# A change to a kernel

A Trainium2 kernel in Tile for eight cores. Each change is traced through the code before it is run; then its result is given, and at the end why.

## The inputs

From the reference program:

~~~python
D_MODEL = 2048
BATCH = 1
SEQ = 256
DEPTH = 2
GRID_W = 64
N_MIXERS = 2
N_SSM_LAYERS = (DEPTH + N_MIXERS - 1) // N_MIXERS
N_NA_LAYERS = DEPTH // N_MIXERS
EXPAND = 2
SSM_D_INNER = EXPAND * D_MODEL
SSM_HEAD_DIM = 64
SSM_HEADS = SSM_D_INNER // SSM_HEAD_DIM
SSM_GROUPS = 8
SSM_STATE = 128
SSM_CONV_W = 7
SSM_CHUNK = 128
SSM_CONV_DIM = SSM_D_INNER + 2 * SSM_GROUPS * SSM_STATE
SSM_IN_DIM = SSM_D_INNER + SSM_CONV_DIM + 2 * SSM_HEADS
NA_D_INNER = EXPAND * D_MODEL
NA_HEAD_DIM = 128
NA_HEADS = NA_D_INNER // NA_HEAD_DIM
NA_WIN_H = 8
NA_WIN_W = 16
NA_IN_DIM = 4 * NA_D_INNER
NORM_EPS = 1e-5
DT_MIN = 1e-3
DT_MAX = 1e-1
kernel_name = "bidir_ssd_natten_hybrid"
_drawn_inputs = setup_float32
def setup_float32(seed: int = 0) -> dict:
    key = jax.random.key(0)
    ks = jax.random.split(key, 16)
    f32 = jnp.float32
    NS, NN = N_SSM_LAYERS, N_NA_LAYERS
    x = jax.random.normal(ks[0], (BATCH, SEQ, D_MODEL), f32)
    norm_w = 1.0 + 0.02 * jax.random.normal(ks[1], (DEPTH, D_MODEL), f32)
    ssm_w_in = jax.random.normal(ks[2], (NS, D_MODEL, SSM_IN_DIM), f32) * D_MODEL ** -0.5
    ssm_conv_w = jax.random.normal(ks[3], (NS, SSM_CONV_W, SSM_CONV_DIM), f32) * SSM_CONV_W ** -0.5
    ssm_conv_b = 0.02 * jax.random.normal(ks[4], (NS, SSM_CONV_DIM), f32)
    dt0 = jnp.exp(jax.random.uniform(ks[5], (NS, 2, SSM_HEADS), f32,
                                     np.log(DT_MIN), np.log(DT_MAX)))
    ssm_dt_bias = dt0 + jnp.log(-jnp.expm1(-dt0))
    ssm_A_log = jnp.log(jax.random.uniform(ks[6], (NS, 2, SSM_HEADS), f32, 1.0, 16.0))
    ssm_D = 1.0 + 0.1 * jax.random.normal(ks[7], (NS, SSM_HEADS), f32)
    ssm_norm_w = 1.0 + 0.02 * jax.random.normal(ks[8], (NS, SSM_D_INNER), f32)
    ssm_w_out = jax.random.normal(ks[9], (NS, SSM_D_INNER, D_MODEL), f32) * SSM_D_INNER ** -0.5
    na_w_in = jax.random.normal(ks[10], (NN, D_MODEL, NA_IN_DIM), f32) * D_MODEL ** -0.5
    na_rpb = 0.1 * jax.random.normal(ks[11], (NN, NA_HEADS, 2 * NA_WIN_H - 1, 2 * NA_WIN_W - 1), f32)
    na_w_out = jax.random.normal(ks[12], (NN, NA_D_INNER, D_MODEL), f32) * NA_D_INNER ** -0.5
    final_norm_w = 1.0 + 0.02 * jax.random.normal(ks[13], (D_MODEL,), f32)
    return {"x": x, "norm_w": norm_w, "ssm_w_in": ssm_w_in, "ssm_conv_w": ssm_conv_w,
            "ssm_conv_b": ssm_conv_b, "ssm_dt_bias": ssm_dt_bias, "ssm_A_log": ssm_A_log,
            "ssm_D": ssm_D, "ssm_norm_w": ssm_norm_w, "ssm_w_out": ssm_w_out,
            "na_w_in": na_w_in, "na_rpb": na_rpb, "na_w_out": na_w_out,
            "final_norm_w": final_norm_w}
def setup_float32(seed=0):
    import zlib
    import numpy as np
    out = dict(_drawn_inputs(seed))
    spreads = {}
    factors = {}
    for name, (base, spread) in spreads.items():
        noise = np.random.default_rng([zlib.crc32(name.encode()), seed]).standard_normal(out[name].shape)
        drawn = base * np.exp(spread * noise) if base else spread * noise
        out[name] = __import__('jax').numpy.asarray(drawn.astype(out[name].dtype))
    for name, factor in factors.items():
        out[name] = (out[name] * factor).astype(out[name].dtype)
    return out
def setup_inputs():
    return {k: jnp.asarray(v).astype(jnp.bfloat16) for k, v in setup_float32(0).items()}
~~~

## The kernel

This version passes the check below. Parts that the changes do not touch are left out, as marked.

~~~python
import numpy as np
import ml_dtypes
from concourse import mybir, bass
F32 = mybir.dt.float32
BF = mybir.dt.bfloat16
ALU = mybir.AluOpType
ACT = mybir.ActivationFunctionType
AX = mybir.AxisListType
EPE, EACT, EDVE, ESP = (
    mybir.EngineType.PE,
    mybir.EngineType.Activation,
    mybir.EngineType.DVE,
    mybir.EngineType.SP,
)
GROUPS = [list(range(8))]
RN2 = 2048.0**0.5
SHARD8 = ("core_a", "core_b", "hbm")
def input_shard_spec():
    return {
        "ssm_w_out": (None, None, SHARD8),
        "na_w_out": (None, None, SHARD8),
        "na_rpb": (None, SHARD8, None, None),
    }
# ... lines 24 to 39 stand in the diff
    x = ins["x"][0]
    w1 = ins["ssm_w_in"][0].rearrange("(k p) c -> p k c", p=128)
# ... lines 42 to 50 stand in the diff
        tc.sbuf_pool(name="act", bufs=1) as act,
        tc.sbuf_pool(name="wrk", bufs=2) as wrk,
        tc.psum_pool(name="ps", bufs=1) as ps,
        tc.tile_pool(name="dram", bufs=1, space=bass.MemoryType.DRAM) as dram,
        tc.manual_schedule(engines={EPE, EACT, EDVE, ESP}),
    ):
        def psum(shape, dt, name, tag="mm"):
            return ps.tile(shape, dt, name=name, tag=tag, bufs=4 if tag == "mm" else 2)
        def wk(shape, dt, name, tag=None, bufs=2):
            return wrk.tile(shape, dt, name=name, tag=tag or name, bufs=bufs)
        wu = cst.tile([128, 512], BF, name="wu")
        DVE.memset(wu[:], 0.0)
        x_sb = act.tile([128, 2, 2048], BF, name="x_sb", tag="y8", bufs=2)
        xr = x.rearrange("(c p) d -> p c d", p=128)
        wx = wts.tile([128, 16, 512], BF, name="wx", tag="w", bufs=5)
        XP = [(0, 2), (2, 4), (4, 8), (8, 12), (12, 16)]
        WP = [(0, 2), (2, 4), (4, 6), (6, 8), (8, 12), (12, 16)]
        def load_x(q, eng):
            a, b = XP[q]
            eng.dma_start(out=x_sb[:, :, a * 128 : b * 128], in_=xr[:, :, a * 128 : b * 128])
        def load_wx(q):
            a, b = WP[q]
            SP.dma_start(out=wx[:, a:b, :], in_=w1[:, a:b, ds(pid * 512 + 4096, 512)])
        load_x(0, SC)
        idt = cst.tile([128, 128], BF, name="idt")
        SC.dma_start(out=idt[:], in_=t_cb[:, 0:128])
        ident = idt[:]
        rows = cst.tile([16, 128], BF, name="rows")
        SC.dma_start(out=rows[:], in_=ins["norm_w"][0].rearrange("(a b) -> a b", b=128))
        load_x(1, SC)
        pid = nc.partition_id()
        load_wx(0)
        load_wx(1)
        load_x(2, SP)
        load_wx(2)
        load_x(3, SP)
        load_wx(3)
        load_wx(4)
        load_x(4, SP)
        load_wx(5)
        wdt = wts.tile([128, 16, 2, 8], BF, name="wdt")
        for q in range(2):
# ... lines 93 to 100 stand in the diff
        for q in range(4):
            SP.dma_start(out=wz[:, 4 * q : 4 * q + 4, :], in_=w1[:, 4 * q : 4 * q + 4, ds(pid * 512, 512)])
        crow = cst.tile([8, 768], BF, name="crow")
        cw = ins["ssm_conv_w"][0]
        cbv = ins["ssm_conv_b"]
        PL.dma_start(out=crow[0:7, 0:512], in_=cw[:, ds(pid * 512, 512)])
        PL.dma_start(
            out=crow[0:7, 512:768].rearrange("p (q c) -> p q c", q=2),
            in_=cw[:, 4096:6144].rearrange("i (q c) -> i q c", q=2)[:, :, ds(pid * 128, 128)],
        )
        PL.dma_start(out=crow[7:8, 0:512], in_=cbv[:, ds(pid * 512, 512)])
        PL.dma_start(
            out=crow[7:8, 512:768].rearrange("p (q c) -> p q c", q=2),
            in_=cbv[:, 4096:6144].rearrange("i (q c) -> i q c", q=2)[:, :, ds(pid * 128, 128)],
        )
        dtbias = cst.tile([128, 2, 8], BF, name="dtbias")
# ... lines 117 to 135 stand in the diff
        wo1 = wts.tile([128, 8, 4, 256], BF, name="wo1", tag="w", bufs=5)
        w1o = ins["ssm_w_out"][0].rearrange("(r t p) c -> p r t c", p=128, t=4)
        for r in range(4):
            SP.dma_start(out=wo1[:, 2 * r : 2 * r + 2], in_=w1o[:, 2 * r : 2 * r + 2])
        SC.preload_act_table_set("natural_log_exp_and_others")
        def warm(n, name):
            p = psum([128, 512], F32, f"warm{name}", tag="aux")
            for i in range(n):
                PE.matmul(p[:], wu[:, 0:128], wu[:], start=(i == 0), stop=(i == n - 1))
        warm(5, "a")
        pads = []
        for idx in range(6):
            pad = act.tile([128, 262], BF, name=f"pad{idx}")
            PL.memset(pad[:, 0:3], 0.0)
            PL.memset(pad[:, 259:262], 0.0)
            pads.append(pad)
        hp = cst.tile([128, 2], F32, name="hp")
        PL.memset(hp[:], -0.5)
        def rs_from_parts(parts, n, name):
            w = parts.shape[1]
            k = int(np.prod(parts.shape[2:]))
            ss = wk([128, w], F32, name + "_ss", bufs=1)
            jk = wk(list(parts.shape), F32, name + "_jk", bufs=1)
            for c in range(w):
                SC.activation(jk[:, c], parts[:, c], ACT.Copy, bias=n * 1e-5 / k, accum_out=ss[:, c : c + 1])
            r = act.tile([128, w], F32, name=name)
            PL.tensor_tensor(r[:], ss[:], hp[:, 0:w], ALU.pow)
            return r
        def bcast(dst, dsth, r, name):
            n = r.shape[1]
            hl = wk([128, 2, n], BF, name + "_hl", bufs=1)
            DVE.tensor_copy(hl[:, 0], r[:])
            DVE.tensor_tensor(hl[:, 1], r[:], hl[:, 0], ALU.subtract)
            p = psum([128, n * 128], F32, name + "_ps", tag="aux")
            for i in range(2):
                for c in range(n):
                    PE.matmul(
                        p[:, c * 128 : (c + 1) * 128],
                        hl[:, i, c : c + 1].to_broadcast([128, 128]),
                        ident,
# ... lines 176 to 178 left out
            SC.activation(dst, p[:], ACT.Copy)
            if dsth is not None:
                SC.activation(dsth, p[:], ACT.Copy, scale=0.5)
        cols = cst.tile([128, 22], F32, name="cols")
        ccol = cst.tile([128, 6, 8], F32, name="ccol")
        pt0 = psum([128, 16], BF, "pt_rows0", tag="aux")
        PE.transpose(pt0[:], rows[:], ident[0:16, 0:16])
        DVE.tensor_scalar(cols[:, 0:16], pt0[:], RN2, None, ALU.mult)
        uT = act.tile([128, 16, 256], BF, name="uT", tag="u8", bufs=1)
        ss0p = wk([128, 2, 5], F32, "ss0p", bufs=1)
        def xtrans(q):
            a, b = XP[q]
            pq = psum([128, b - a, 256], BF, f"pxT{q}", tag="tp")
            for kt in range(a, b):
                for c in range(2):
                    PE.transpose(
                        pq[:, kt - a, c * 128 : (c + 1) * 128], x_sb[:, c, kt * 128 : (kt + 1) * 128], ident
                    )
            for kt in range(a, b):
                DVE.tensor_scalar(uT[:, kt, :], pq[:, kt - a, :], cols[:, kt : kt + 1], None, ALU.mult)
            for c in range(2):
                junk = wk([128, 512], BF, "junk", "jb", 1)
# ... lines 201 to 206 left out
        pxs = [psum([128, 2, 256], F32, f"px{t}") for t in range(2)]
        px = [pxs[t // 2][:, t % 2, :] for t in range(4)]
        rs0b = act.tile([128, 256], F32, name="rs0b")
        def xproj(lo, hi, ts=range(4)):
            for kt in range(lo, hi):
                for t in ts:
                    PE.matmul(
                        px[t],
# ... lines 215 to 220 left out
        def diag(idx, eng):
            dg = act.tile([128, 7, 128], BF, name=f"dg{idx}", tag="dg", bufs=4)
            if eng is PL:
                PL.tensor_tensor(
                    dg[:],
                    ident.unsqueeze(1).to_broadcast([128, 7, 128]),
                    ccol[:, idx, 0:7].unsqueeze(2).to_broadcast([128, 7, 128]),
                    ALU.mult,
                )
            else:
                for i in range(7):
                    DVE.tensor_scalar(dg[:, i, :], ident, ccol[:, idx, i : i + 1], None, ALU.mult)
            diags[idx] = dg
        def make_pad(idx, p):
            DVE.tensor_tensor(pads[idx][:, 3:259], p, rs0b[:], ALU.mult)
        xtrans(0)
        warm(2, "b")
        xproj(0, 1)
        xtrans(1)
        xproj(1, 2)
        xtrans(2)
        xproj(2, 4)
        pt = psum([128, 6, 8], BF, "pt_crow", tag="aux")
        for i in range(6):
            PE.transpose(pt[:, i, :], crow[:, i * 128 : (i + 1) * 128], ident[0:8, 0:8])
        DVE.tensor_copy(ccol[:], pt[:])
        diag(4, PL)
        xproj(4, 6)
# ... lines 249 to 262 stand in the diff
        rs0 = rs_from_parts(ss0p[:], 2048.0, "rs0")
# ... lines 264 to 272 stand in the diff
            for kt in range(16):
                PE.matmul(
                    pdt[:, c, :],
                    uT[:, kt, c * 128 : (c + 1) * 128],
                    wdt[:, kt, :, :].rearrange("p a b -> p (a b)"),
                    start=(kt == 0),
                    stop=(kt == 15),
                )
        xproj(14, 16, (2, 3))
        for idx in (0, 1):
            make_pad(idx, px[idx])
        raw = wk([128, 2, 16], F32, "raw", bufs=1)
        for c in range(2):
            DVE.scalar_tensor_tensor(
                raw[:, c, :], pdt[:, c, :], rs0[:, c : c + 1], dtbias[:].rearrange("p a b -> p (a b)"), ALU.mult, ALU.add
            )
        Ae = wk([128, 16], F32, "Ae", bufs=1)
        SC.activation(Ae[:], alog[:].rearrange("p a b -> p (a b)"), ACT.Exp)
        ab = wk([128, 2, 16], F32, "ab", bufs=1)
        SC.activation(ab[:], raw[:], ACT.Abs)
        SC.activation(ab[:], ab[:], ACT.Exp, scale=-1.0)
        SC.activation(ab[:], ab[:], ACT.Ln, bias=1.0)
        S1all = [act.tile([128, 8, 1], F32, name=f"S1all{c}") for c in range(2)]
        dt = act.tile([128, 2, 16], F32, name="dt")
        DVE.scalar_tensor_tensor(dt[:], raw[:], 0.0, ab[:], ALU.max, ALU.add)
# ... lines 298 to 322 stand in the diff
                PE.matmul(pbc[idx][:], wt[:, kt, :], uT[:, kt, :], start=(kt == 0), stop=(kt == 15))
        xs = [act.tile([128, 256], BF, name=f"xs{t}") for t in range(4)]
        bcT = [act.tile([128, 256], BF, name=f"bcT{t}") for t in range(2)]
        gx = {}
        def conv_pe(idx):
            pc = psum([128, 256], F32, f"pc{idx}", tag="mm" if idx == 0 else "tp")
            for i in range(7):
                PE.matmul(pc[:], diags[idx][:, i, :], pads[idx][:, i : i + 256], start=(i == 0), stop=(i == 6))
            gx[idx] = pc
        def silu(res, idx):
            if idx in diags:
                SC.activation(res, gx[idx][:], ACT.Silu, bias=ccol[:, idx, 7:8])
            else:
                SC.activation(res, gx[idx][:], ACT.Silu)
        def conv_taps(idx, eng):
            g = wk([128, 256], F32, "cg2", bufs=3)
            gx[idx] = g
            yield SC.activation(
                g[:], pads[idx][:, 0:256], ACT.Identity, scale=ccol[:, idx, 0:1], bias=ccol[:, idx, 7:8]
            )
            for i in range(1, 7):
                yield eng.scalar_tensor_tensor(
                    g[:], pads[idx][:, i : i + 256], ccol[:, idx, i : i + 1], g[:], ALU.mult, ALU.add
                )
        def run(gen, n=99):
# ... lines 348 to 392 stand in the diff
        for c in range(2):
            DVE.memset(S1all[c][:], 0.0)
        silu(bcT[0][:], 4)
        silu(bcT[1][:], 5)
        silu(xs[0][:], 0)
        silu(xs[3][:], 3)
        silu(xs[2][:], 2)
        silu(xs[1][:], 1)
        BT, CT = bcT
        pz = {}
        def zproj(c, tp, lo=0, hi=16):
            tk = slice(c * 128, (c + 1) * 128)
            if lo == 0:
                pz[c, tp] = psum([128, 2, 128], F32, f"pz{c}{tp}")
            for kt in range(lo, hi):
                for t in (2 * tp, 2 * tp + 1):
                    PE.matmul(
                        pz[c, tp][:, t % 2, :],
                        wz[:, kt, t * 128 : (t + 1) * 128],
                        uT[:, kt, tk],
                        start=(kt == 0 and t % 2 == 0),
                        stop=(kt == 15 and t % 2 == 1),
                    )
        zst = {}
        def zgate(c, tp):
            tk = slice(c * 128, (c + 1) * 128)
            zg = wk([128, 2, 128], F32, "zg", "f1", 4)
            DVE.tensor_tensor(
                zg[:], pz[c, tp][:], rs0b[:, tk].unsqueeze(1).to_broadcast([128, 2, 128]), ALU.mult
            )
            if tp == 0:
                zst[c] = wk([128, 4, 128], F32, "zs", "f2", 3)
            SC.activation(zst[c][:, 2 * tp : 2 * tp + 2, :], zg[:], ACT.Silu)
        xd = {}
        xt = {}
        def xtok(c):
# ... lines 429 to 482 stand in the diff
                DVE.tensor_tensor(
                    o[:],
                    pyo[c][:].rearrange("p (h e) -> p h e", h=8),
                    eu[:, 2 + c, :].unsqueeze(2).to_broadcast([128, 8, 64]),
                    ALU.mult,
                )
            for h in range(8 if c == 1 else 0):
# ... lines 490 to 506 stand in the diff
                    yo[c][:, 2 * t : 2 * t + 2, :].rearrange("p h e -> p (h e)"),
                    ident,
                    start=False,
                    stop=(t == 3),
                )
            py[c] = p
        Yall = [act.tile([128, 2, 8, 256], BF, name=f"Yall{c}", tag="y8", bufs=2) for c in range(2)]
        Hall = [act.tile([128, 8, 256], BF, name=f"Hall{c}") for c in range(2)]
        S2all = [act.tile([128, 8, 1], F32, name=f"S2all{c}") for c in range(2)]
        hres = act.tile([128, 2, 256], F32, name="hres")
        wq = {}
        def load_w2(i, parts, gate):
            if i not in wq:
                wq[i] = wts.tile([128, 2, 8, 512], BF, name=f"w2_{i}", tag="w", bufs=5)
            w = wq[i]
            for q in parts:
                m, hf = q // 2, q % 2
                if gate is not None:
                    DVE.tensor_copy(w[0:1, m, 4 * hf, 0:1], gate)
                SP.dma_start(
                    out=w[:, m, 4 * hf : 4 * hf + 4, :],
                    in_=w2[:, m, 4 * hf : 4 * hf + 4, ds(pid * 512 + 4096 * i, 512)],
                )
        korder = [(m, r) for m in range(2) for r in range(8)]
        rs2b = act.tile([128, 2, 128], F32, name="rs2b", tag="g2", bufs=6)
        rs2h = act.tile([128, 2, 128], F32, name="rs2h", tag="g2", bufs=6)
        pp = {}
        def proj(i, c, lo=0, hi=16, heads=range(4)):
            key = (i, c, heads[0])
            if key not in pp:
                pp[key] = psum([128, len(heads), 128], F32, f"pq{i}{c}{heads[0]}")
            p = pp[key]
            for n in range(lo, hi):
                m, r = korder[n]
                for j, h in enumerate(heads):
                    PE.matmul(
# ... lines 543 to 550 left out
        with tc.collective(
            replica_groups=GROUPS,
            shared_outs=[y[:, tp] for y in Yall for tp in range(2)] + [t[:] for t in S1all + Hall + S2all],
            sems=10,
        ) as cc:
            def bc(dst, src, k):
                n = cc.remote_dma_broadcast_einops(dst, src, remote_sem=cc.sems[k], repeat="R p f -> S p R f")
                cc.wait_inc(cc.sems[k], n, acquire=[dst])
            ysq = {}
            ysb = [act.tile([128, 4, 128], BF, name=f"ys{c}", tag="ys", bufs=2) for c in range(2)]
            def ysend(c, tp):
                for t in (2 * tp, 2 * tp + 1):
                    DVE.scalar_tensor_tensor(
                        ysb[c][:, t, :], py[c][:, t, :], cols[:, 18 + t : 19 + t], zst[c][:, t, :], ALU.mult, ALU.mult
                    )
                bc(Yall[c][:, tp], ysb[c][:, 2 * tp : 2 * tp + 2, :].rearrange("p t f -> p (t f)"), 2 * c + tp)
            def ysquare(c):
                yg = wk([128, 4, 128], BF, "yg", bufs=1)
                DVE.tensor_tensor(yg[:], py[c][:], zst[c][:], ALU.mult)
                sq = wk([128, 4, 128], BF, "sq", bufs=2)
                SC.activation(sq[:], yg[:], ACT.Square)
                ysq[c] = sq
                return yg[0:1, 0, 0:1]
# ... lines 574 to 580 stand in the diff
                return s1
# ... lines 582 to 616 stand in the diff
            ymat(1)
            zgate(1, 1)
            s1 = ystat(0)
            load_w2(1, (2,), s1[0:1, 0:1])
            ysend(1, 0)
            ysend(1, 1)
            ysquare(1)
            Ub = act.tile([128, 4, 6, 64], BF, name="Ub", tag="u8", bufs=1)
            ph = {}
            def o1(c, lo, hi):
                if c not in ph:
                    ph[c] = psum([128, 256], F32, f"ph{c}")
                for n in range(lo, hi):
                    tp, r, t = n // 16, n // 2 % 8, n % 2 + n // 16 * 2
                    PE.matmul(
                        ph[c][:],
                        Yall[c][:, tp, r, (t % 2) * 128 : (t % 2 + 1) * 128],
                        wo1[:, r, t, :],
# ... lines 635 to 639 left out
            def hmake(c):
                rs1[c] = rs_from_parts(S1all[c][:].rearrange("p r c -> p c r"), 4096.0, f"rs1{c}")
                hb[c] = wk([128, 256], BF, "hb")
                DVE.scalar_tensor_tensor(hb[c][:], ph[c][:], rs1[c][:], xres[:, c, :], ALU.mult, ALU.add)
            def hsend(c):
                pht = psum([128, 2, 128], BF, f"pht{c}", tag="tp")
                for m in range(2):
                    PE.transpose(pht[:, m, :], hb[c][:, m * 128 : (m + 1) * 128], ident)
                hs = act.tile([128, 256], BF, name=f"hs{c}")
                DVE.tensor_scalar(hs[:, 0:128], pht[:, 0, :], cols[:, 16:17], None, ALU.mult)
                SC.activation(hs[:, 128:256], pht[:, 1, :], ACT.Copy, scale=cols[:, 17:18])
                bc(Hall[c][:], hs[:], 6 + c)
                DVE.scalar_tensor_tensor(hres[:, c, :], ph[c][:], rs1[c][:], xres[:, c, :], ALU.mult, ALU.add)
                s2 = act.tile([128, 1], F32, name=f"s2{c}")
                junk2 = wk([128, 256], BF, "junk2", "jb", 1)
# ... lines 655 to 671 left out
            for h in range(4):
                src = ins["na_rpb"][0, h, 4:11, 15:31]
                SP.dma_start(
# ... lines 675 to 677 left out
            for half in range(2):
                DVE.tensor_copy(Ub[64 * half : 64 * half + 1, 0, 0, 0:1], hs[64 * half : 64 * half + 1, 0:1])
                SP.dma_start(
# ... lines 681 to 685 left out
            w2o = ins["na_w_out"][0].rearrange("(r t p) c -> p r t c", p=128, t=4)
            for r in range(4):
                DVE.tensor_copy(wo2[0:1, 2 * r, 0, 0:1], gate)
                SP.dma_start(out=wo2[:, 2 * r : 2 * r + 2], in_=w2o[:, 2 * r : 2 * r + 2])
        kT = act.tile([128, 4, 2, 128], BF, name="kT", tag="g2", bufs=6)
        vall = act.tile([128, 2, 512], BF, name="vall", tag="g2", bufs=6)
# ... lines 692 to 695 left out
        pvs = {}
        def vproj(c, lo, hi):
            if lo == 0:
                pvs[c] = psum([128, 512], F32, f"pv{c}")
            pv = pvs[c]
            for n in range(lo, hi):
                m, r = korder[n]
                PE.matmul(
                    pv[:], Hall[c][:, r, m * 128 : (m + 1) * 128], wq[2][:, m, r, :], start=(n == 0), stop=(n == 15)
                )
            if hi < 16:
                return
            vt = vall[:, c]
            SC.activation(vt, pv[:], ACT.Copy, scale=r2[c][:])
            v.append(vt)
        def kevac(c):
            DVE.tensor_tensor(
                kT[:, :, c, :], pp[1, c, 0][:], rs2b[:, c, :].unsqueeze(1).to_broadcast([128, 4, 128]), ALU.mult
# ... lines 714 to 720 stand in the diff
        FP = [slice(0, 89), slice(89, 130)]
        Fall = [
            wts.tile([128, 8, 129], F32, name="Fall0", tag="wbc", bufs=2),
            wts.tile([128, 8, 130], F32, name="Fall1", tag="wbc", bufs=2),
        ]
        qT = {}
        en = {}
        def qevac(c):
            qT[c] = act.tile([128, 4, 128], BF, name=f"qT{c}", tag="g2", bufs=6)
            DVE.tensor_tensor(
                qT[c][:], pp[0, c, 0][:], rs2b[:, c, :].unsqueeze(1).to_broadcast([128, 4, 128]), ALU.mult
            )
        def scores(c, hh):
            p = psum([128, 2, 256], F32, f"pS{c}{hh}", tag="tp")
            for j in range(2):
                h = 2 * hh + j
                PE.matmul(
                    p[:, j, :], qT[c][:, h, :], kT[:, h].rearrange("p c t -> p (c t)"), start=True, stop=True
                )
            s = wk([128, 2, 256], F32, "s", "f2", 3)
            DVE.scalar_tensor_tensor(
# ... lines 742 to 745 left out
                ALU.mult,
                ALU.add,
            )
            nm = wk([128, 2], F32, "nm")
            DVE.tensor_reduce(nm[:], s[:], AX.X, ALU.max, negate=True)
            return s, nm
        def exps(sn):
            s, nm = sn
            e = wk([128, 2, 256], BF, "e")
            den = wk([128, 2], F32, "den")
            for j in range(2):
                SC.activation(e[:, j, :], s[:, j, :], ACT.Exp, bias=nm[:, j : j + 1], accum_out=den[:, j : j + 1])
            return e, den
        def normalise(c, hh, ed):
            e, den = ed
            rd = wk([128, 2], F32, "rd")
            DVE.reciprocal(rd[:], den[:])
            n = act.tile([128, 2, 256], BF, name=f"en{c}{hh}", tag="dg", bufs=4)
            for j in range(2):
                DVE.tensor_scalar(n[:, j, :], e[:, j, :], rd[:, j : j + 1], None, ALU.mult)
            en[c, hh] = n
        def gate_z(c, h0, nh):
            zg = wk([128, nh, 128], F32, "zg", "f1", 4)
            DVE.tensor_tensor(
                zg[:], pp[3, c, h0][:], rs2h[:, c, :].unsqueeze(1).to_broadcast([128, nh, 128]), ALU.mult
            )
            zt = wk([128, nh, 128], F32, "zt", "f1", 4)
            SC.activation(zt[:], zg[:], ACT.Tanh)
            return zg, zt
        def gate_z2(c, h0, nh, zgt):
            zg, zt = zgt
            zz = wk([128, nh, 128], F32, "zz", bufs=2)
            DVE.scalar_tensor_tensor(zz[:], zt[:], 1.0, zg[:], ALU.add, ALU.mult)
            return zz
        PT = {}
        def ptrans(c, hh):
            pT = psum([128, 2, 2, 128], BF, f"pPT{c}{hh}", tag="aux")
            for j in range(2):
                for kb in range(2):
                    PE.transpose(pT[:, j, kb, :], en[c, hh][:, j, kb * 128 : (kb + 1) * 128], ident)
            PT[c, hh] = wk([128, 2, 2, 128], BF, "PT", bufs=2)
            SC.activation(PT[c, hh][:], pT[:], ACT.Copy)
        def pvmat(po, c, hh, j0):
            for j in range(2):
                h = 2 * hh + j
                for kb in range(2):
                    PE.matmul(
# ... lines 793 to 798 left out
        fw = cst.tile([128, 256], F32, name="fw")
        stat2(0)
        SC.preload_act_table_set("exp_and_others")
        DVE.tensor_scalar(fw[:], fwb[:], RN2, None, ALU.mult)
# ... lines 803 to 836 left out
        ) as cc:
            def bc2(dst, src, k):
                n = cc.remote_dma_broadcast_einops(dst, src, remote_sem=cc.sems[k], repeat="R p f -> S p R f")
                cc.wait_inc(cc.sems[k], n, acquire=[dst])
            def osend(c, j, po, j0, zz):
                o = act.tile([128, 2, 128], BF, name=f"os{c}{j}")
                DVE.tensor_tensor(o[:], po[:, j0 : j0 + 2, :], zz[:], ALU.mult)
                bc2(Oall[c][:, j], o[:].rearrange("p h t -> p (h t)"), 2 * c + j)
            proj(3, 0, 0, 8, (2, 3))
            po = psum([128, 4, 128], F32, "po0", tag="tp")
# ... lines 847 to 860 left out
            po1 = psum([128, 2, 128], F32, "po1", tag="tp")
# ... lines 862 to 864 left out
            po2 = psum([128, 2, 128], F32, "po2", tag="tp")
# ... lines 866 to 869 left out
            def final_rs(c):
# ... lines 871 to 873 left out
                else:
                    parts = Fall[1][:, :, 0:130:129].rearrange("p r c -> p c r").unsqueeze(1)
                    src = Fall[1][:].bitcast(BF)[:, :, 2:258]
                o = act.tile([128, 8, 256], BF, name=f"o_sb{c}", tag="r4", bufs=2)
                k = int(np.prod(parts.shape[2:]))
                ss = wk([128, 1], F32, f"rf{c}_ss", bufs=1)
                jk = wk(list(parts.shape), F32, f"rf{c}_jk", bufs=1)
                SC.activation(jk[:], parts, ACT.Copy, bias=2048.0 * 1e-5 / k, accum_out=ss[:])
                rf = act.tile([128, 1], F32, name=f"rf{c}")
                SC.activation(ss[:], ss[:], ACT.Ln)
                SC.activation(rf[:], ss[:], ACT.Exp, scale=-0.5)
                return rf, src, o
            def final_out(c, rf, src, o):
                ov = out[c * 128 : (c + 1) * 128, :]
                for lo, hi, eng, q in ((0, 2, DVE, SP), (6, 8, SC, SC), (2, 6, DVE, SP)):
                    if eng is DVE:
                        DVE.tensor_scalar(o[:, lo:hi], src[:, lo:hi], rf[:], None, ALU.mult)
                    else:
                        SC.activation(o[:, lo:hi], src[:, lo:hi], ACT.Copy, scale=rf[:])
                    q.dma_start(out=ov[:, lo * 256 : hi * 256], in_=o[:, lo:hi].rearrange("p r c -> p (r c)"))
            def fsend(c, dst, pf, lo, n, k):
                hf = wk([128, n], F32, "hf", bufs=1)
                DVE.tensor_tensor(hf[:], pf[:], hres[:, c, lo : lo + n], ALU.add)
# ... lines 897 to 899 left out
                junk3 = wk([128, n], BF, "junk3", "jb", 1)
                SC.activation(junk3[:], hf[:], ACT.Square, accum_out=fs[:, q : q + 1])
                DVE.tensor_tensor(fs[:, a : a + n // 2].bitcast(BF), hf[:], fw[:, lo : lo + n], ALU.mult)
                bc2(dst, fs[:], k)
            pf0 = psum([128, 256], F32, "pf0")
            for t in range(4):
                for r in range(8):
                    PE.matmul(
# ... lines 908 to 914 left out
            for hc, (lo, n) in enumerate(((0, 176), (176, 80))):
                pf1 = psum([128, n], F32, f"pf1{hc}")
                for t in range(4):
                    for r in range(8):
                        PE.matmul(
# ... lines 920 to 930 left out
~~~

## The check

Each version is built for the chip and then run in the instruction-level simulator with its race detector on. The run must end, and the outputs must be finite and agree with the reference within bounds. A version can fail by a data race, a semaphore race, a deadlock, NaN or inf, wrong values, a read of memory that it has not written, or a refusal by the build. The simulator fills memory that was never written with NaN and refuses most reads of bytes that still belong to an earlier tile. Tile gives a tile its slot at its first write; tiles of one tag take their slots in the order in which the code first writes them, while other ready work may be reordered; a deadlock over slots is found when the kernel is built. The race detector takes semaphore waits and drains, with what follows from them, as order. Queue order serves between TensorE's matmuls and transposes, except in the row-tile case below; on another engine it does not order a compute instruction's write after an earlier compute instruction's read, whatever the distance. It also counts as data races, when nothing orders them, two engines on one PSUM bank and 32-partition quadrant, reads included; two matmuls from different row tiles of one tiling mode into one bank and quadrant; and two Pool instructions in which different Q7 cores both read or both write the same 16 partitions, the cores being counted from each operand's start partition. A wait on an engine's compute instruction covers its earlier compute instructions. Most reads of SBUF or PSUM bytes last written under another tensor's name are refused, padding included.

## Change 1, to the kernel above

~~~diff
--- before.py
+++ after.py
@@ -24,16 +24,13 @@
 def _consts():
     i = np.arange(128)
     k, l = i[:, None], i[None, :]
-    cb = np.zeros((128, 448), np.float32)
+    cb = np.zeros((128, 192), np.float32)
     cb[:, 0:128] = k == l
-    cb[:, 128:256] = k <= l
-    cb[:, 256:384] = k >= l
     c = np.arange(64)
     cs = np.clip(c - 8, 0, 48)
     ok = (c[None, :] >= cs[:, None]) & (c[None, :] < cs[:, None] + 16)
-    cb[:, 384:448] = np.tile(np.where(ok, 0.0, -1e30), (2, 1))
-    sel = (np.arange(512)[None, :] // 64 == np.arange(8)[:, None]).astype(np.float32)
-    return cb.astype(ml_dtypes.bfloat16), sel.astype(ml_dtypes.bfloat16)
+    cb[:, 128:192] = np.tile(np.where(ok, 0.0, -1e30), (2, 1))
+    return cb.astype(ml_dtypes.bfloat16)
 def kernel(tc, ins, outs):
     nc = tc.nc
     PE, DVE, SC, PL, SP = nc.tensor, nc.vector, nc.scalar, nc.gpsimd, nc.sync
@@ -42,9 +39,7 @@
     w2 = ins["na_w_in"][0].rearrange("(g m p) c -> p m g c", p=128, m=2)
     out = outs[0][0]
     ds = bass.ds
-    cb_np, sel_np = _consts()
-    t_cb = nc.inline_tensor(cb_np, name="cst_bf")
-    t_sel = nc.inline_tensor(sel_np, name="cst_sel")
+    t_cb = nc.inline_tensor(_consts(), name="cst_bf")
     with (
         tc.sbuf_pool(name="cst", bufs=1) as cst,
         tc.sbuf_pool(name="wts", bufs=1) as wts,
@@ -93,8 +88,6 @@
             SP.dma_start(out=wdt[:, :, q, :], in_=w1[:, :, ds(pid * 8 + 10240 + 64 * q, 8)])
         wB = wts.tile([128, 16, 128], BF, name="wB", tag="wbc", bufs=2)
         SP.dma_start(out=wB[:], in_=w1[:, :, ds(pid * 128 + 8192, 128)])
-        cbf = cst.tile([128, 320], BF, name="cbf")
-        SP.dma_start(out=cbf[:], in_=t_cb[:, 128:448])
         wC = wts.tile([128, 16, 128], BF, name="wC", tag="wbc", bufs=2)
         SP.dma_start(out=wC[:], in_=w1[:, :, ds(pid * 128 + 9216, 128)])
         wz = wts.tile([128, 16, 512], BF, name="wz", tag="w", bufs=5)
@@ -117,19 +110,42 @@
         alog = cst.tile([128, 2, 8], BF, name="alog")
         PL.dma_start(out=dtbias[:], in_=ins["ssm_dt_bias"][0][:, ds(pid * 8, 8)].partition_broadcast(128))
         PL.dma_start(out=alog[:], in_=ins["ssm_A_log"][0][:, ds(pid * 8, 8)].partition_broadcast(128))
-        triF = cbf[:, 0:128]
-        triB = cbf[:, 128:256]
-        maskf = cbf[:, 256:320]
-        sel = cst.tile([8, 512], BF, name="sel")
-        SC.dma_start(out=sel[:], in_=t_sel[:])
-        ones = cst.tile([128, 1], BF, name="ones")
-        PL.memset(ones[:], 1.0)
+        Drep = cst.tile([128, 8], BF, name="Drep")
+        PL.dma_start(out=Drep[:], in_=ins["ssm_D"][0, ds(pid * 8, 8)].partition_broadcast(128))
+        onesw = cst.tile([128, 128], BF, name="onesw")
+        PL.memset(onesw[:], 1.0)
+        ones = onesw[:, 0:1]
+        def mask(t, lo_only, a, b, base, op):
+            v = t[0:64, :] if lo_only else t[:]
+            n = t.shape[1]
+            PL.affine_select(
+                v, onesw[0 : 64 if lo_only else 128, 0:n], [[b, n]], op, 0.0, base=base, channel_multiplier=a
+            )
+        def mtile(name, n=128):
+            return cst.tile([128, n], BF, name=name)
+        triFt, triBt, Mft, Mbt, L0, L1, T64 = (
+            mtile("triF"), mtile("triB"), mtile("Mf"), mtile("Mb"), mtile("L0"), mtile("L1"), mtile("T64", 64)
+        )
+        mask(T64, False, 1, -1, -64, ALU.is_ge)
+        mask(T64, True, -1, 1, 0, ALU.is_ge)
+        T8 = cst.tile([128, 64, 8], BF, name="T8")
+        PL.tensor_copy(T8[:], T64[:].unsqueeze(2).to_broadcast([128, 64, 8]))
+        mask(Mft, False, 1, -1, 0, ALU.is_gt)
+        mask(Mbt, False, -1, 1, 0, ALU.is_gt)
+        mask(triBt, False, 1, -1, 0, ALU.is_ge)
+        mask(triFt, False, -1, 1, 0, ALU.is_ge)
+        mask(L0, False, -1, 1, 64, ALU.is_gt)
+        mask(L0, True, 1, -1, 0, ALU.is_gt)
+        mask(L1, False, -1, 1, 0, ALU.is_gt)
+        mask(L1, True, 1, -1, 64, ALU.is_gt)
+        triF, triB, Mf, Mb = triFt[:], triBt[:], Mft[:], Mbt[:]
+        Lu = (L0, L1)
         rows2 = cst.tile([6, 128], BF, name="rows2")
         SC.dma_start(out=rows2[0:2, :], in_=ins["norm_w"][1, ds(pid * 256, 256)].rearrange("(a b) -> a b", b=128))
         SC.dma_start(out=rows2[2:6, :], in_=ins["ssm_norm_w"][0, ds(pid * 512, 512)].rearrange("(a b) -> a b", b=128))
-        d8 = cst.tile([8, 1], BF, name="d8")
-        SC.dma_start(out=d8[:], in_=ins["ssm_D"][0, ds(pid * 8, 8)].rearrange("(a b) -> a b", b=1))
         fwb = cst.tile([128, 256], BF, name="fwb")
+        maskf = cst.tile([128, 64], BF, name="maskf")
+        SP.dma_start(out=maskf[:], in_=t_cb[:, 128:192])
         xres = act.tile([128, 2, 256], BF, name="xres")
         SP.dma_start(out=xres[:], in_=xr[:, :, ds(pid * 256, 256)])
         SP.dma_start(out=fwb[:], in_=ins["final_norm_w"][ds(pid * 256, 256)].partition_broadcast(128))
@@ -249,14 +265,9 @@
         diag(0, DVE)
         xtrans(3)
         xproj(6, 8)
-        pD = psum([128, 4], F32, "pD", tag="aux")
-        for t in range(4):
-            PE.matmul(pD[:, t : t + 1], sel[:, t * 128 : (t + 1) * 128], d8[:], start=True, stop=True)
         pt2 = psum([128, 6], BF, "pt_rows2", tag="aux")
         PE.transpose(pt2[:], rows2[:], ident[0:6, 0:6])
         xproj(8, 10)
-        Dc = act.tile([128, 4], F32, name="Dc")
-        DVE.tensor_copy(Dc[:], pD[:])
         DVE.tensor_scalar(cols[:, 16:18], pt2[:, 0:2], RN2, None, ALU.mult)
         DVE.tensor_scalar(cols[:, 18:22], pt2[:, 2:6], 64.0, None, ALU.mult)
         xtrans(4)
@@ -264,9 +275,6 @@
         xproj(10, 14)
         diag(5, PL)
         bcast(rs0b[:], None, rs0, "rs0b")
-        dgD = act.tile([128, 4, 128], BF, name="dgD")
-        for t in range(4):
-            DVE.tensor_scalar(dgD[:, t, :], ident, Dc[:, t : t + 1], None, ALU.mult)
         xproj(14, 16, (0, 1))
         pdt = psum([128, 2, 16], F32, "pdt", tag="aux")
         for c in range(2):
@@ -298,25 +306,58 @@
         dtAb = act.tile([128, 2, 16], BF, name="dtAb")
         for c in range(2):
             DVE.scalar_tensor_tensor(dtAb[:, c, :], dt[:, c, :], -1.0, Ae[:], ALU.mult, ALU.mult)
-        R = {}
-        rr = [act.tile([128, 2, 8, 128], BF, name=f"R{c}", tag="r4", bufs=2) for c in range(2)]
-        def rmat(d, c, eng):
-            eng.tensor_tensor(
-                rr[c][:, d],
-                (triB if d else triF).unsqueeze(1).to_broadcast([128, 8, 128]),
-                dtAb[:, c, d * 8 : d * 8 + 8].unsqueeze(2).to_broadcast([128, 8, 128]),
-                ALU.mult,
-            )
-            R[d, c] = rr[c][:, d]
+        Sst = act.tile([128, 4, 8], BF, name="Sst")
+        def stack():
+            p = psum([128, 4, 8], F32, "pst", tag="aux")
+            for c in range(2):
+                for u in range(2):
+                    for d in range(2):
+                        PE.matmul(
+                            p[64 * d : 64 * d + 64, 2 * c + u, :],
+                            ident[:, 64 * u : 64 * u + 64],
+                            dtAb[:, c, 8 * d : 8 * d + 8],
+                            start=True,
+                            stop=True,
+                        )
+            DVE.tensor_copy(Sst[:], p[:])
+        rr = [act.tile([128, 2, 64, 8], BF, name=f"R{c}", tag="r4", bufs=2) for c in range(2)]
+        def rmat(c):
+            for u in range(2):
+                DVE.tensor_tensor(
+                    rr[c][:, u], T8[:], Sst[:, 2 * c + u].unsqueeze(1).to_broadcast([128, 64, 8]), ALU.mult
+                )
         E = []
+        dl = []
+        base = act.tile([128, 2, 2, 8], F32, name="base")
+        diff = act.tile([128, 2, 2, 8], F32, name="diff")
         def decay(c):
             e = act.tile([128, 8, 128], BF, name=f"E{c}", tag="g2", bufs=6)
-            for q in range(2):
-                p = psum([128, 4, 128], F32, f"pE{c}{q}", tag="aux")
-                PE.matmul(p[:], Mf, R[0, c][:, 4 * q : 4 * q + 4, :], start=True, stop=False)
-                PE.matmul(p[:], Mb, R[1, c][:, 4 * q : 4 * q + 4, :], start=False, stop=True)
-                SC.activation(e[:, 4 * q : 4 * q + 4, :], p[:], ACT.Exp)
+            for u in range(2):
+                p = psum([128, 64, 8], F32, f"pE{c}{u}", tag="tp" if u else "aux")
+                PE.matmul(p[:], Lu[u][:], rr[c][:, u], start=True, stop=True)
+                SC.activation(e[:, :, 64 * u : 64 * u + 64].rearrange("p h j -> p j h"), p[:], ACT.Exp)
             E.append(e)
+        def dtsel():
+            for u in range(2):
+                a, b = (8, 0) if u == 0 else (0, 8)
+                PL.tensor_tensor(base[:, :, u], dt[:, :, a : a + 8], eu[:, 4 + u : 8 : 2], ALU.mult)
+                PL.tensor_tensor(diff[:, :, u], dt[:, :, b : b + 8], base[:, :, u], ALU.subtract)
+            for c in range(2):
+                g = act.tile([128, 8, 128], BF, name=f"dl{c}", tag="g2", bufs=6)
+                for u in range(2):
+                    tri = triFt[:, 0:64] if u == 0 else Mft[:, 64:128]
+                    for h in range(8):
+                        PL.tensor_scalar(
+                            g[:, h, 64 * u : 64 * u + 64],
+                            tri,
+                            diff[:, c, u, h : h + 1],
+                            base[:, c, u, h : h + 1],
+                            ALU.mult,
+                            ALU.add,
+                        )
+                dl.append(g)
+        def escale(c):
+            DVE.tensor_tensor(E[c][:], E[c][:], dl[c][:], ALU.mult)
         pbc = [psum([128, 256], F32, f"pbc{i}") for i in range(2)]
         def bcproj(idx, wt, lo=0, hi=16):
             for kt in range(lo, hi):
@@ -348,45 +389,47 @@
             for _ in range(n):
                 if next(gen, None) is None:
                     break
-        for c in range(2):
-            rmat(1, c, PL)
-        rmat(0, 1, PL)
         def umat():
-            pu = psum([128, 4, 8], F32, "pu", tag="aux")
+            pu = psum([128, 8, 8], F32, "pu", tag="aux")
             PE.matmul(pu[:, 0, :], Mf, dtAb[:, 0, 0:8], start=True, stop=True)
             PE.matmul(pu[:, 1, :], Mb, dtAb[:, 1, 8:16], start=True, stop=True)
             PE.matmul(pu[:, 2, :], triB, dtAb[:, 0, 8:16], start=True, stop=True)
             PE.matmul(pu[:, 3, :], triF, dtAb[:, 1, 0:8], start=True, stop=True)
+            for c in range(2):
+                PE.matmul(pu[:, 4 + 2 * c, :], Mb[64:128], dtAb[64:128, c, 8:16], start=True, stop=True)
+                PE.matmul(pu[:, 5 + 2 * c, :], Mf[0:64], dtAb[0:64, c, 0:8], start=True, stop=True)
             SC.activation(eu[:], pu[:], ACT.Exp)
         conv_pe(0)
-        eu = act.tile([128, 4, 8], F32, name="eu")
-        bcproj(0, wB)
-        make_pad(3, px[3])
-        Mfb = cst.tile([128, 2, 128], BF, name="Mfb")
-        DVE.tensor_scalar(Mfb[:].rearrange("p a b -> p (a b)"), cbf[:, 0:256], -1.0, 1.0, ALU.mult, ALU.add)
-        Mf, Mb = Mfb[:, 0], Mfb[:, 1]
-        make_pad(2, px[2])
-        rmat(0, 0, DVE)
+        eu = act.tile([128, 8, 8], F32, name="eu")
         c3 = conv_taps(3, DVE)
         c2 = conv_taps(2, DVE)
         c1 = conv_taps(1, DVE)
-        for g in (c1, c3, c2):
-            run(g, 1)
+        run(c1, 1)
+        stack()
         umat()
+        dtsel()
+        make_pad(3, px[3])
+        rmat(0)
+        rmat(1)
+        make_pad(2, px[2])
+        run(c3, 1)
+        run(c2, 1)
+        bcproj(0, wB)
         decay(0)
+        decay(1)
         taps = [(c3, c2, c1)[i % 3] for i in range(18)]
         def tap(n):
             for _ in range(n):
                 run(taps.pop(0), 1)
-        tap(6)
+        tap(5)
         make_pad(4, pbc[0][:])
-        tap(6)
+        tap(3)
         bcproj(1, wC)
         make_pad(5, pbc[1][:])
         conv_pe(4)
-        decay(1)
         conv_pe(5)
-        tap(6)
+        escale(0)
+        tap(10)
         dto = act.tile([128, 2, 8], F32, name="dto")
         DVE.tensor_tensor(dto[:, 0, :], eu[:, 0, :], dt[:, 0, 0:8], ALU.mult)
         DVE.tensor_tensor(dto[:, 1, :], eu[:, 1, :], dt[:, 1, 8:16], ALU.mult)
@@ -429,54 +472,51 @@
             p = psum([128, 512], BF, f"pxt{c}", tag="tp")
             for t in range(4):
                 PE.transpose(p[:, t * 128 : (t + 1) * 128], xs[t][:, c * 128 : (c + 1) * 128], ident)
-            xall = act.tile([128, 4, 8, 64], BF, name=f"xall{c}", tag="r4", bufs=2)
+            xall = act.tile([128, 3, 8, 64], BF, name=f"xall{c}", tag="r4", bufs=2)
             if c == 1:
                 DVE.tensor_copy(xall[:, 0].rearrange("p h e -> p (h e)"), p[:])
             else:
                 SC.activation(xall[:, 0].rearrange("p h e -> p (h e)"), p[:], ACT.Copy)
             xt[c] = xall
+        coef = act.tile([128, 2, 8], F32, name="coef")
+        def ownfac():
+            bp = wk([128, 256], BF, "bp", bufs=1)
+            DVE.tensor_tensor(bp[:], BT[:], CT[:], ALU.mult)
+            p = psum([128, 2], F32, "pown", tag="aux")
+            for c in range(2):
+                PE.matmul(p[:, c : c + 1], bp[:, c * 128 : (c + 1) * 128], ones, start=True, stop=True)
+            own = wk([128, 2], F32, "own", bufs=1)
+            SC.activation(own[:], p[:], ACT.Copy)
+            for c in range(2):
+                DVE.scalar_tensor_tensor(
+                    coef[:, c, :], dt[:, c, 8:16], own[:, c : c + 1], Drep[:], ALU.mult, ALU.add
+                )
         def xscale(key, c, eng):
-            n, sc = {"f": (1, dt[:, c, 0:8]), "b": (2, dt[:, c, 8:16]), "o": (3, dto[:, c, :])}[key]
+            n, sc = {"d": (1, coef[:, c, :]), "o": (2, dto[:, c, :])}[key]
             xx = xt[c][:, n]
-            if eng is SC:
-                for h in range(8):
-                    SC.activation(xx[:, h], xt[c][:, 0, h], ACT.Copy, scale=sc[:, h : h + 1])
-            else:
-                eng.tensor_tensor(
-                    xx, xt[c][:, 0], sc.unsqueeze(2).to_broadcast([128, 8, 64]), ALU.mult
-                )
+            eng.tensor_tensor(xx, xt[c][:, 0], sc.unsqueeze(2).to_broadcast([128, 8, 64]), ALU.mult)
             xd[key, c] = xx
         cbx = {}
         G = {}
         pcb = {}
-        gm = {}
         def cbmat(c):
             p = psum([128, 256], F32, f"pcb{c}", tag="aux")
             PE.matmul(p[:], BT[:, c * 128 : (c + 1) * 128], CT[:], start=True, stop=True)
             pcb[c] = p
-        def cbcross(c):
-            m = act.tile([128, 128], BF, name=f"cbX{c}")
-            SC.activation(m[:], pcb[c][:, (1 - c) * 128 : (2 - c) * 128], ACT.Copy)
+        def cbcopy(c):
+            m = act.tile([128, 256], BF, name=f"cb{c}")
+            SC.activation(m[:], pcb[c][:], ACT.Copy)
             cbx[c] = m
-        def gmask(c):
-            m = wk([128, 2, 128], BF, "cbm", bufs=2)
-            DVE.tensor_tensor(
-                m[:],
-                pcb[c][:, c * 128 : (c + 1) * 128].unsqueeze(1).to_broadcast([128, 2, 128]),
-                cbf[:, 0:256].rearrange("p (d l) -> p d l", d=2),
-                ALU.mult,
-            )
-            gm[c] = m
-        def gmat(c, key, eng):
-            g = act.tile([128, 8, 128], BF, name=f"G{key}{c}", tag="g2", bufs=6)
-            m = gm[c][:, 0 if key == "F" else 1]
-            eng.tensor_tensor(g[:], E[c][:], m.unsqueeze(1).to_broadcast([128, 8, 128]), ALU.mult)
-            G[key, c] = g
+        def gmat(c):
+            g = act.tile([128, 8, 128], BF, name=f"G{c}", tag="g2", bufs=6)
+            m = cbx[c][:, c * 128 : (c + 1) * 128]
+            DVE.tensor_tensor(g[:], E[c][:], m.unsqueeze(1).to_broadcast([128, 8, 128]), ALU.mult)
+            G[c] = g
         yo = {}
         pyo = {}
         def yother(c):
             pyo[c] = psum([128, 512], F32, f"pyo{c}", tag="tp")
-            PE.matmul(pyo[c][:], cbx[1 - c][:], xd["o", 1 - c].rearrange("p h e -> p (h e)"), start=True, stop=True)
+            PE.matmul(pyo[c][:], cbx[1 - c][:, c * 128 : (c + 1) * 128], xd["o", 1 - c].rearrange("p h e -> p (h e)"), start=True, stop=True)
         def yscale(c):
             o = act.tile([128, 8, 64], BF, name=f"yo{c}")
             if c == 0:
@@ -490,17 +530,14 @@
                 SC.activation(
                     o[:, h], pyo[c][:, h * 64 : h * 64 + 64], ACT.Copy, scale=eu[:, 2 + c, h : h + 1]
                 )
+            DVE.tensor_tensor(o[:], o[:], xd["d", c], ALU.add)
             yo[c] = o
         py = {}
         def ymat(c):
-            tk = slice(c * 128, (c + 1) * 128)
             p = psum([128, 4, 128], F32, f"py{c}")
-            for t in range(4):
-                PE.matmul(p[:, t, :], dgD[:, t, :], xs[t][:, tk], start=(t == 0), stop=False)
             for h in range(8):
                 o = p[64 * (h % 2) : 64 * (h % 2) + 64, h // 2, :]
-                PE.matmul(o, xd["f", c][:, h, :], G["F", c][:, h, :], start=False, stop=False)
-                PE.matmul(o, xd["b", c][:, h, :], G["B", c][:, h, :], start=False, stop=False)
+                PE.matmul(o, xt[c][:, 0, h, :], G[c][:, h, :], start=(h < 2), stop=False)
             for t in range(4):
                 PE.matmul(
                     p[:, t, :],
@@ -574,7 +611,7 @@
             def ystat(c):
                 pss = psum([128, 1], F32, f"pss{c}", tag="aux")
                 for t in range(4):
-                    PE.matmul(pss[:], ysq[c][:, t, :], ones[:], start=(t == 0), stop=(t == 3))
+                    PE.matmul(pss[:], ysq[c][:, t, :], ones, start=(t == 0), stop=(t == 3))
                 s1 = act.tile([128, 1], F32, name=f"s1{c}")
                 DVE.tensor_copy(s1[:], pss[:])
                 bc(S1all[c][:], s1[:], 4 + c)
@@ -582,35 +619,31 @@
             zproj(0, 0, 0, 8)
             cbmat(0)
             cbmat(1)
-            gmask(0)
-            cbcross(1)
-            cbcross(0)
-            gmat(0, "F", DVE)
-            gmat(0, "B", DVE)
+            cbcopy(0)
+            cbcopy(1)
+            gmat(0)
             zproj(0, 0, 8, 16)
             xtok(1)
             xtok(0)
+            ownfac()
             xscale("o", 1, PL)
+            xscale("d", 0, PL)
             xscale("o", 0, PL)
-            xscale("f", 1, PL)
-            xscale("b", 1, PL)
-            xscale("f", 0, DVE)
-            xscale("b", 0, DVE)
-            gmask(1)
+            xscale("d", 1, PL)
+            escale(1)
             zproj(0, 1)
             yother(0)
             yscale(0)
             zgate(0, 0)
             zgate(0, 1)
             ymat(0)
-            gmat(1, "F", DVE)
             yother(1)
             zproj(1, 0)
             ysend(0, 0)
             ysend(0, 1)
             gate = ysquare(0)
             load_w2(1, (1,), gate)
-            gmat(1, "B", DVE)
+            gmat(1)
             yscale(1)
             zproj(1, 1)
             zgate(1, 0)
@@ -714,7 +747,7 @@
             )
         def bias_mask():
             u = Ub[:].rearrange("p h i c -> p (h i) c")
-            DVE.tensor_tensor(u, u, maskf.unsqueeze(1).to_broadcast([128, 24, 64]), ALU.add)
+            DVE.tensor_tensor(u, u, maskf[:].unsqueeze(1).to_broadcast([128, 24, 64]), ALU.add)
         Oall = [
             act.tile([128, 2, 8, 256], BF, name=f"Oall{c}", tag="y8", bufs=2) for c in range(2)
         ]
~~~

### Trace

1. The diff in order.
   - `_consts` shrinks to 192 columns; `sel` and the triangles are dropped.
   - `cbf` is dropped.
   - New `cst` tiles are built on Pool: `Drep`, `onesw`, seven mask tiles and `T8`. `maskf` becomes its own tile, and `d8` goes.
   - `pD`, `Dc` and `dgD` go.
   - `Sst` and `stack()` are new (tag "aux"). `rmat` and `decay` work per 64-column half (tags "r4", "aux", "tp"). `dtsel` and `escale` are new (`dl` in tag "g2").
   - `umat` grows `pu` to [128,8,8] with four K=64 matmuls, and the call order around it changes.
   - `xall` shrinks to 3 planes; `coef` and `ownfac` are new; `cbcopy` replaces `cbcross` and `gmask`; `gmat` yields one G; `yscale` adds `xd["d"]`; `ymat` loses D and the second G.
   - `ystat` takes `ones` as an AP, the call order in the collective changes, and `maskf[:]` is used in `bias_mask`.

2. Constants. `idt` reads columns 0:128 and `maskf` reads 128:192, which now hold the tiled window mask. `maskf` is written by its DMA before `bias_mask` reads it. Closed.

3. Masks. In `T64`, rows 64..127 keep p-j-64>=0 and rows 0..63 are rewritten with j>=p. For p=70, j runs 0..6. That gives k<=l for the forward rows and i>=j for the backward rows. `L0` rows 0..63 hold p>m, and rows 64..127 hold m>p-64. `L1` rows 0..63 hold p+64>m, and rows 64..127 hold m>p. `Mf` is k>l and `Mb` is k<l, as 1-triF and 1-triB were. Each mask starts with a full write, so nothing is unwritten. The two writes to one tile start at the same partition, so each core keeps its own 16 partitions.

4. `stack()`. Is the half-output layout legal? `p[64*d : 64*d+64, 2*c+u, :]` has M=64, K=128, columns 8(2c+u)..+8. First trip: c=0,u=0,d=0 writes partitions 0..63. Last: c=1,u=1,d=1 writes 64..127, columns 24..31. Each is a single start/stop matmul, so clearing bits harms no accumulation. All use the full row span; only the column tile differs, in disjoint quadrants. Row 64d+i receives `dtAb[64u+i, c, 8d..]`. Closed.

5. Values of `decay`. For u=0, l<64: forward terms m<k<=l lie in half 0, so they are complete. Backward terms for m>=64 omit k=64..m-1. The missing factor is `eu[4+2c]` = exp of the sum over k in 64..m-1 of the backward decay, from `Mb[64:128]`. For u=1 the missing forward factor is `eu[5+2c]` from `Mf[0:64]`. `eu[:, 4 + u : 8 : 2]` picks 4,6 or 5,7. `tri*diff+base` gives dt_f for m<=l and dt_b·factor for m>l at u=0, and the mirror at u=1. The diagonal carries only dt_f; `coef` = dt_b·(B·C)+D supplies the rest through `xd["d"]`. The values agree with the old formula.

6. `decay` PSUM. [128,64,8] F32 is 2048 bytes, one bank each. Both `rr` halves are filled by `rmat(c)` before `decay(c)`, and the permuted Exp output covers all of `e`. Closed.

7. `umat`. Four matmuls contract 128 partitions into `pu[:, 0..3, :]`. Then, for c=0, `PE.matmul(pu[:, 4 + 2 * c, :], Mb[64:128], dtAb[64:128, c, 8:16], ...)` contracts partitions 64..127, and the next, `PE.matmul(pu[:, 5 + 2 * c, :], Mf[0:64], dtAb[0:64, c, 0:8], ...)`, contracts 0..63. The loop's sequence is row start 64, 0, 64, 0, writing columns 32..39, 40..47, 48..55, 56..63. `pu` is 64 F32, 256 bytes, hence one bank, and every output spans all 128 partitions, hence all four quadrants.

8. Do these sit in different row tiles? The Trainium skill's TensorE page takes the row position from where the operands start in SBUF: 64 for one, 0 for the next, both 64 rows by 128 columns, so one tiling mode. Its PSUM page says different row tiles may not access one PSUM bank at the same time and that software must synchronise them. Disjoint columns do not help, since the collision is by bank and quadrant.

9. Does anything order them? The operands `Mb`, `Mf` and `dtAb` are ready before the first of the pair, and no other engine acts between two consecutive PE lines, so no wait chain runs through another engine. The language gives two TensorE instructions on one bank queue order only, which does not cover row tiles. The sole consumer, `SC.activation(eu[:], pu[:], ACT.Exp)`, comes after all eight. The pair stays unordered on every schedule, for c=0 and again for c=1.

10. Slots, where a build deadlock would come earlier. Tag "g2", bufs 6: dl0, dl1, E0, E1, G0, G1 fill it; `rs2b` follows after `escale`/`gmat` free slots. "r4": R0 and R1 are released by `decay` before the `xall` tiles. "aux" bufs 2: `pst` is freed by the `Sst` copy, `pu` by Exp. "mm" bufs 4: pxs0, pxs1, pc0, pbc0; pbc1 takes pxs0's slot after `make_pad` 0 and 1. No cycle appears. Taps: 5+3+10=18, matching the list.

11. `ymat`. `start=(h < 2)`: h=0 clears quadrants 0 and 1, h=1 clears 2 and 3; h=2..7 find clear bits and overwrite disjoint columns, then the identity matmuls accumulate. All use full K, so only column tiles differ. Pool operands (`affine_select`, `tensor_scalar`, `xscale`) are all in SBUF. Closed.

12. Weighing. Arithmetic, slots, first writes and operand placement hold. The fault is the unordered pair of K=64 matmuls at row starts 64 and 0 into `pu`'s one bank, certain on every schedule. The forecast is a data race reported at `umat`.

Verdict before the run: it fails with a data race (chance of passing: 4 in 100).

### Result

The version failed with a data race.

~~~text
concourse.bass_interp.WorkerRaceCondition: Worker process crashed during simulation: 1 (exit code 1), 2 (exit code 1), 3 (exit code 1), 4 (exit code 1), 5 (exit code 1), 6 (exit code 1), 7 (exit code 1), 8 (exit code 1)
Worker 1 raised bass_rust.PsumBankConflict: PSUM bank conflict (core 0): PE WRITE(pu_498) and the earlier PE WRITE(pu_498) both use PSUM bank 0, partitions 0-31, and nothing orders them: the earlier instruction is PE instruction #334 and engine PE is only synchronized with PE instructions through #286. PSUM collision: two Tensor Engine matmuls from different row tiles (stationary operands at SBUF partitions 64 and 0, tiling mode 64x128) write the same PSUM bank quadrant (partitions 0-127 and 0-127) without ordering. The PE array runs different row tiles of one tiling mode concurrently; on trn2 [cut]
Prior Instruction I-503 :  PE Matmult out=[dt.float32@pu_498_set+32:[[64, 128], [1, 8]]] in=[dt.bfloat16@dtAb_461_set+2056:[[32, 64], [1, 8]], dt.bfloat16@Mb_167_set+8192:[[128, 64], [1, 128]]] start_tensor_calc=True stop_tensor_calc=True tile_size=(64, 128) tile_position=(64, 0) ldweights=False  layer=timed_kernel
Current Instruction I-504 :  PE Matmult out=[dt.float32@pu_498_set+40:[[64, 128], [1, 8]]] in=[dt.bfloat16@dtAb_461_set:[[32, 64], [1, 8]], dt.bfloat16@Mf_166_set:[[128, 64], [1, 128]]] start_tensor_calc=True stop_tensor_calc=True tile_size=(64, 128) tile_position=(0, 0) ldweights=False  layer=timed_kernel
Prior Instruction Traceback:
File "kernel.py", line 409, in kernel
umat()
File "kernel.py", line 399, in umat
PE.matmul(pu[:, 4 + 2 * c, :], Mb[64:128], dtAb[64:128, c, 8:16], start=True, stop=True)
~~~

## Trying a fix

Steps 7 to 9 found it. Of the message, I-503, position (64, 0), is the c=0 `Mb[64:128]` matmul at offset 32, and I-504, position (0, 0), the `Mf[0:64]` one at offset 40. Keeping both sums needs full-row matmuls whose moving operand is zero in the unwanted half.

~~~diff
--- before.py
+++ after.py
@@ -391,4 +391,8 @@
                     break
         def umat():
+            dtAz = act.tile([128, 2, 16], BF, name="dtAz")
+            DVE.memset(dtAz[:], 0.0)
+            DVE.tensor_copy(dtAz[0:64, :, 0:8], dtAb[0:64, :, 0:8])
+            DVE.tensor_copy(dtAz[64:128, :, 8:16], dtAb[64:128, :, 8:16])
             pu = psum([128, 8, 8], F32, "pu", tag="aux")
             PE.matmul(pu[:, 0, :], Mf, dtAb[:, 0, 0:8], start=True, stop=True)
@@ -397,6 +401,6 @@
             PE.matmul(pu[:, 3, :], triF, dtAb[:, 1, 0:8], start=True, stop=True)
             for c in range(2):
-                PE.matmul(pu[:, 4 + 2 * c, :], Mb[64:128], dtAb[64:128, c, 8:16], start=True, stop=True)
-                PE.matmul(pu[:, 5 + 2 * c, :], Mf[0:64], dtAb[0:64, c, 0:8], start=True, stop=True)
+                PE.matmul(pu[:, 4 + 2 * c, :], Mb, dtAz[:, c, 8:16], start=True, stop=True)
+                PE.matmul(pu[:, 5 + 2 * c, :], Mf, dtAz[:, c, 0:8], start=True, stop=True)
             SC.activation(eu[:], pu[:], ACT.Exp)
         conv_pe(0)
~~~

All eight matmuls into `pu` now span the full 128 rows, so queue order serves. The zero rows of `dtAz` add nothing, and `eu` keeps its columns and values. `dtAz` costs 64 bytes of data per partition and no PSUM slot; its three writes are ordered by Tile. What remains is a later fault that this early stop hid, in the rearranged decay, the Pool work or the rounding; the printed arithmetic gives no sign of one. Chance of passing: 85 in 100.

The patched version passed the check.

The pass confirms that the row-tile pair was the fault and that the matmuls' full-row form with `dtAz` gives values within bounds; the patched version was not run on a chip. The patch cures the fault: both half sums remain, and no row tile but the full-height one writes `pu`. It adds three small writes on DVE. The try's word "needs" was too strong: a second PSUM tile for the `Mf[0:64]` sums, with its own Exp, would put the two row tiles in different banks and should also serve, though it was not run.

## Why change 1 failed

The deciding rule stands in the message and in the Trainium skill's PSUM page: different row tiles may not access one bank at once, and software must keep them apart. Before the change `umat` held only four matmuls, each contracting all 128 partitions, so queue order was enough.

A chip would be harmed too: the PSUM page measured error 1004 for such writes at 4 or more fp32 columns per matmul, and each output here has 8.

The trace in hindsight. Steps 7 to 9 decided it, and they hold against the message. The patched version keeps `stack()`, `L0`/`L1`, `dtsel`, the split diagonal and `ymat` as traced, so its pass agrees with steps 3 to 6, 10 and 11, within the check's bounds and in the simulator. Step 10 rested partly on left-out lines for the slots.

To carry over. When a change slices matmul operands to part of the contraction partitions, list each matmul's row start. Any two matmuls of one tiling mode with different row starts that write one PSUM bank and quadrant, neighbours or not, need an order beyond the queue's between them, even at disjoint columns; otherwise give them different banks or the full row span.
